# A change to a kernel

A Trainium2 kernel in raw Bass. Each change is traced through the code before it is run; then its result is given, and at the end why.

## The inputs

From the reference program:

~~~python
D_MODEL = 1024
BATCH = 1
SEQ = 128
DEPTH = 1
DEC_BATCH = 1
DEC_SEQ = 512
PAST_LEN = 128
GRID_W = 64
RMS_EPS = 1e-6
S5_WIDTH = D_MODEL // 2
S5_GROUP = 16
S5_GROUPS = S5_WIDTH // S5_GROUP
S5_STATE = 64
HG_HEADS = 4
HG_DK = 128
HG_DV = (D_MODEL // 2) // HG_HEADS
HG_WIDTH = HG_HEADS * HG_DV
HG_KW = HG_HEADS * HG_DK
HG_CHUNK = 64
N_EXPERTS = 16
N_GROUPS = 4
EXPERTS_PER_GROUP = N_EXPERTS // N_GROUPS
TOP_K = 2
D_FF = D_MODEL
MOE_BLOCK = 128
IN_COLS = S5_WIDTH + 3 * HG_KW + 2 * HG_WIDTH + 2 * D_MODEL
IN_SPLITS = (S5_WIDTH, S5_WIDTH + HG_KW, S5_WIDTH + 2 * HG_KW, S5_WIDTH + 3 * HG_KW,
             S5_WIDTH + 3 * HG_KW + HG_WIDTH, S5_WIDTH + 3 * HG_KW + 2 * HG_WIDTH,
             S5_WIDTH + 3 * HG_KW + 2 * HG_WIDTH + D_MODEL)
kernel_name = 'hybrid_s5_hgrn2_moe_diffusion_step'
~~~

The reference program's inputs, by name, type and shape:

~~~text
x_prompt: float32 [1, 128, 1024]
x_sample: float32 [1, 512, 1024]
state_s5_re: float32 [1, 1, 2, 32, 64]
state_s5_im: float32 [1, 1, 2, 32, 64]
state_hg: float32 [1, 1, 2, 4, 128, 128]
c: float32 [1, 1024]
c_ctx: float32 [1024]
w_ada: float32 [1, 1024, 6144]
b_ada: float32 [1, 6144]
norm1_w: float32 [1, 1024]
norm2_w: float32 [1, 1024]
w_in: float32 [1, 1024, 5120]
s5_lam_re: float32 [1, 2, 32, 64]
s5_lam_im: float32 [1, 2, 32, 64]
s5_log_step: float32 [1, 2, 32]
s5_b_re: float32 [1, 32, 64, 16]
s5_b_im: float32 [1, 32, 64, 16]
s5_c_re: float32 [1, 32, 16, 64]
s5_c_im: float32 [1, 32, 16, 64]
s5_d: float32 [1, 32, 16]
s5_w_glu: float32 [1, 512, 512]
s5_b_glu: float32 [1, 512]
hg_lb_logits: float32 [1, 2, 512]
hg_norm_w: float32 [1, 512]
w_br_s5: float32 [1, 512, 1024]
w_br_hg: float32 [1, 512, 1024]
w_out: float32 [1, 1024, 1024]
router_w: float32 [1024, 16]
router_b: float32 [16]
moe_w_gate: float32 [1, 16, 1024, 1024]
moe_w_up: float32 [1, 16, 1024, 1024]
moe_w_down: float32 [1, 16, 1024, 1024]
norm_f_w: float32 [1024]
~~~

## The kernel

This version passes the check below. Parts that the changes do not touch are left out, as marked.

~~~python
import itertools
import numpy as np
import concourse.bass as bass
from concourse import mybir
from contextlib import ExitStack
F32 = mybir.dt.float32
I32 = mybir.dt.int32
U8 = mybir.dt.uint8
ALU = mybir.AluOpType
ACT = mybir.ActivationFunctionType
AX = mybir.AxisListType
P = 128
D = 1024
KD = D // P
SAMPLE = 512
# ... lines 16 to 18 left out
CH = TOK // P
SCH = SAMPLE // P
EPS = 1e-6
BLK = 8
NB = TOK // BLK
# ... lines 24 to 29 left out
TWO_PI = 6.283185307179586
MAGIC = 12582912.0
HEADS = 4
LEVELS = 7
# ... lines 34 to 39 stand in the diff
X_ROWS = (NBLK + 2) * MB
Y_ROWS = NBLK * MB
DFF = 1024
KF = DFF // P
# ... lines 44 to 62 left out
CONST = {"ident": (0, 128), "ones": (128, 128), "before": (256, 128), "lower": (384, 16), "eps": (400, 1),
         "select": (402, 2), "ident32": (404, 32)}
CONST_COLS = 448
def hybrid_step(nc, x_t, x_rows, pos_rows, small, const, masks, stream, w_out, norm_f, hg_state, router_w,
                w_gate, w_up, w_down, y_rows, s5_new, hg_new):
    ctx = ExitStack()
    with ctx:
        def sem(name):
            return ctx.enter_context(nc.semaphore(name))
        base = nc.sbuf_base
        base = (base + 63) // 64 * 64
        def at(name, offset, shape, dt=F32):
            return nc.alloc_sbuf_tensor_at(name, shape, dt, offset=base + offset)
# ... lines 76 to 85 left out
        mask = put("masks", [P, SMALL_LEVELS, TILE], U8)
# ... lines 87 to 107 left out
        qs0 = top[0]
# ... lines 109 to 126 left out
        att_d = put("att_diagonal", [P, CH, HEADS, TILE])
# ... lines 128 to 132 left out
        mask_f = at("masks_f32", ff0 + 20480, [P, SMALL_LEVELS, TILE])
        rms = at("rms", qs0, [P, 2, HALF])
# ... lines 135 to 151 left out
        g_hg = at("g_out", qs0, [P, HEADS, TOK])
# ... lines 153 to 156 left out
        merged = at("merged", qs0, [P, KD, TOK])
        gates = at("gates", qs0 + 20480, [P, 2, 2, 2, HALF])
        mtmp = at("merge_tmp", qs0 + 30720, [P, 2, HALF])
        diag = at("row_diag", qs0 + 33280, [P, 2, 512])
        a2_row = at("scale2_row", pool0, [P, 2, D])
        b2_row = at("shift2_row", pool0 + 8192, [P, 2, D])
        wo = at("w_out_sb", pool0 + 30720, [P, KD, D])
        xp = at("x_and_pos", pool0 + 63488, [P, 2, 2, D])
        x2 = at("x2", small_end, [P, CH, D])
        g2_row = at("gate2_row", ring0, [P, 2, D])
        nf_row = at("norm_f_row", ring0 + 8192, [P, D])
        g1_row = at("gate1_row", gone, [P, 2, D])
        h2 = at("h2", qs0 + 20480, [P, CH, D])
        h2_t = [at(f"h2_t{c}", ring0 + 12288 + 4096 * (c % 3), [P, KD, P]) for c in range(CH)]
        zero = at("zero", end, [P, 512])
        pick = at("last_tokens", ring0 + 17408, [P, 2, CH, 2, MB])
        pick0 = at("first_tokens", ring0 + 22528, [P, CH, MB])
        pick_t = at("last_tokens_t", qs0, [P, 2, CH, P])
# ... lines 175 to 184 left out
        raw = at("router_raw", end + 7296, [P, CH, EXPERTS])
        part = at("router_parts", end + 7616, [P, 2, P])
        assert end + 7616 + 1024 <= top[0]
        rms2 = at("row_rms", gone + 24 * 320 + 2560 + 320, [P, 8 * CH])
# ... lines 189 to 195 stand in the diff
        silu = at("silu_tmp", qs0 + 8192, [P, 2, 256])
        acts = at("activations", qs0 + 10240, [P, 2, 256])
        y_last = at("y_last", qs0 + 12288, [P, 2, 2, 512])
        got = [at(f"gathered{i}", qs0 + 20480 + i * 4096, [P, D])[:, :] for i in range(4)]
        b_at = SMALL["b_re"][0]
        y_last_rows = y_last[:, :, :, :].rearrange("p u v n -> p (u v n)")
        stage = [at("staged0", end + 4096, [P, D])[:, :], sm[:, b_at:b_at + D], at("staged2", ring0 + 12288, [P, D])[:, :],
                 y_last_rows[:, 0:D], y_last_rows[:, D:2 * D], at("staged5", qs0 + 36864, [P, D])[:, :]] + got
        assert end + 8192 <= top[0] and len(stage) == STAGED and qs0 + 40960 <= end - 23 * 4096
        fin = [at(f"final{i}", pool0 + (10 + i) * 4096, [P, D]) for i in range(CH)]
        fsq = at("final_sq", pool0 + 15 * 4096, [P, D])
        ps = ctx.enter_context(nc.psum_tensor("ps", [P, 8, 512], F32))
        def pair(job):
            n = job % 3
            return ps[:, 2 * n:2 * n + 2, 0:HALF]
        def pair_flat(job):
            n = job % 3
            return ps[:, 2 * n:2 * n + 2, :]
        def bank(job):
            return ps[:, 6 + job % 2, :]
        u_dram = nc.dram_tensor("u_scratch", [4, P, BLK, NB], F32, kind="Internal").ap()
        g_dram = nc.dram_tensor("g_scratch", [GROUPS, GC, BLK, NB], F32, kind="Internal").ap()
        x_sorted = nc.dram_tensor("x_sorted", [X_ROWS, D], F32, kind="Internal").ap()
        y_sorted = nc.dram_tensor("y_sorted", [Y_ROWS, D], F32, kind="Internal").ap()
# ... lines 220 to 233 left out
        gu_in = [sem(f"gu_in{s}") for s in range(KF)]
        dn_in = [sem(f"dn_in{s}") for s in range(KF)]
# ... lines 236 to 241 left out
        gu_done = sem("gu_done")
# ... lines 243 to 261 left out
        states_ready = sem("states_ready")
        rw_in = sem("rw_in")
        rw_ready = sem("rw_ready")
# ... lines 265 to 271 stand in the diff
        got_in = [sem(f"got_in{s}") for s in range(CH)]
# ... lines 273 to 279 stand in the diff
        y_last_ready = sem("y_last_ready")
        summed = sem("summed")
        c_ready = sem("c_ready")
# ... lines 283 to 301 left out
        xt_copied = sem("xt_copied")
# ... lines 303 to 313 left out
        dest_ready = sem("dest_ready")
        logit_in = sem("logit_in")
        sel_ready = sem("sel_ready")
# ... lines 317 to 323 stand in the diff
        for name, count in (("ada1a", 2), ("ss1", 1), ("ada1b", 2), ("u", 4), ("v", 5), ("gt", 8), ("x", 8), ("ff", 4), ("fb_a", 2),
                            ("mid", 34), ("head", 9), ("gate", 12), ("h2t", 10)):
            A[name] = n
# ... lines 327 to 342 left out
        ident, ones = con("ident"), con("ones")
# ... lines 344 to 348 left out
        Y_ZERO = (EXPERTS - 2) * MB
# ... lines 350 to 383 left out
        def _(sp):
# ... lines 385 to 390 left out
            with sp.Fori(1, TILES // RING) as i:
                for s in range(RING):
                    sp.wait_ge(tile_used, i * RING + (s - RING + 1))
                    sp.dma_start(ring[:, s, :, :], stream[bass.ds(i * RING + s, 1), :, :, :]
# ... lines 395 to 406 left out
            def first_expert(slots):
                for n in slots:
                    f, kind = n // 3, n % 3
                    sp.dma_start(w_slot[n][:, :, :], (w_gate, w_up, w_down)[kind][0, f, :, :, :])\
# ... lines 411 to 426 left out
            def next_expert(n, staged):
                b = sp.value_load(rint[0:1, bass.ds(n + START, 1)], min_val=0, max_val=NBLK)
                e = sp.value_load(rint[0:1, bass.ds(n + EXPERT, 1)], min_val=0, max_val=EXPERTS - 1)
# ... lines 430 to 433 left out
            def load_staged(e, s):
                sp.dma_start(stage[s], (w_gate, w_up)[s % 2][bass.ds(e, 1), s // 2, :, :, :]
                             .rearrange("a p k c -> p (a k c)")).then_inc(stage_in[s], 16)
            def load_rest(b, e, staged):
                sp.wait_ge(gu_done, b * KF + (staged // 2 + 1))
                sp.sem_inc(gate_free, 1)
                for f in range(staged // 2, KF):
                    if f > staged // 2:
                        sp.wait_ge(gu_done, b * KF + (f + 1))
                    sp.dma_start(w_slot[3 * f][:, :, :], w_gate[bass.ds(e, 1), f, :, :, :]
                                 .rearrange("a p k c -> p (a k) c")).then_inc(gu_in[f], 16)
                    sp.dma_start(w_slot[3 * f + 1][:, :, :], w_up[bass.ds(e, 1), f, :, :, :]
# ... lines 446 to 450 left out
                for f in range(KF):
                    sp.wait_ge(down_done, b * KF + (f + 1))
                    sp.dma_start(w_slot[3 * f + 2][:, :, :], w_down[bass.ds(e, 1), f, :, :, :]
                                 .rearrange("a p k c -> p (a k) c")).then_inc(dn_in[f], 16)
            sp.wait_ge(act_took, h2_job("L", CH - 1) + 1)
            sp.wait_ge(route_ready, 1)
            first_b = sp.value_load(rint[0:1, START + 1:START + 2], min_val=0, max_val=NBLK)
            second = sp.value_load(rint[0:1, EXPERT + 1:EXPERT + 2], min_val=0, max_val=EXPERTS - 1)
# ... lines 459 to 467 stand in the diff
            with sp.Fori(2, EXPERTS - 1) as n:
                next_expert(n, STAGED)
            with sp.Fori(EXPERTS - 1, EXPERTS) as n:
# ... lines 471 to 485 left out
        def _(pool):
# ... lines 487 to 502 left out
            for r in range(0, X_ROWS, P):
                n = min(P, X_ROWS - r)
                pool.dma_start(x_sorted[r:r + n, :].rearrange("r (h d) -> r h d", h=2), bc(zero[0:n, :], 1, 2))\
# ... lines 506 to 537 left out
            for c in range(CH):
                for j in range(2):
                    pool.indirect_dma_start(out=x_sorted, out_offset=bass.IndirectOffsetOnAxis(ap=dest(c, j), axis=0),
                                            in_=h2[:, c, :], in_offset=None).then_inc(x_scattered, 16)
# ... lines 542 to 544 left out
            with pool.Fori(1, EXPERTS - 1) as n:
                b = pool.value_load(rint[0:1, bass.ds(n + START, 1)], min_val=0, max_val=NBLK)
                for s in range(STAGED):
# ... lines 548 to 550 left out
                    if s % 2 == 0:
                        pool.wait_ge(gu_done, b * KF + (f + 1))
# ... lines 553 to 560 left out
            for c in range(CH):
                if c >= 2:
                    pool.wait_ge(got_used, c - 1)
                for j in range(2):
                    pool.indirect_dma_start(out=got[2 * (c % 2) + j], out_offset=None, in_=y_sorted,
                                            in_offset=bass.IndirectOffsetOnAxis(ap=dest(c, j), axis=0))\
                        .then_inc(got_in[c], 16)
        @block.scalar
        def _(act):
# ... lines 570 to 577 left out
            def take(job, out, func, src=None, **kw):
                act.wait_ge(for_act, job + 1)
                nc.scalar.activation(out, pair(job) if src is None else src, func, **kw).then_inc(act_took, 1)
            def take_rows(job, out, count):
                take(job, out[:, 0:count * P], ACT.Copy, pair_flat(job)[:, 0, 0:count * P])
# ... lines 583 to 592 left out
            nc.scalar.activation(rms[:, :, :], pair(A["ss1"]), ACT.Ln, scale=1.0 / D, bias=eps).then_inc(rms_log, 1)
# ... lines 594 to 606 left out
            def halves(ap):
# ... lines 608 to 622 left out
            for n in range(8):
# ... lines 624 to 626 left out
                src = pair(job).rearrange("p a (i b) -> p a i b", b=NB)
# ... lines 628 to 631 left out
                nc.scalar.activation(xh[:, SB + 1:NB + 1, c0:c0 + 8].rearrange("p s (a i) -> p a i s", a=2), two,
                                     ACT.Copy).then_inc(act_took, 1)
            for m in range(4):
                take(A["ff"] + m, halves(ff[:, m, :]), ACT.Sigmoid)
            def take_fb(m):
                take(fb_job(m), halves(fb[:, m, :]), ACT.Sigmoid)
            def take_q(m):
                take(q_job(m), halves(q[:, m, :]), ACT.Silu)
# ... lines 640 to 646 left out
            def take_out_gate(i):
                take(mid_job("O", i), halves(g_hg[:, i, :]), ACT.Silu)
# ... lines 649 to 655 left out
            def join(level, pieces):
                half = 1 << level
                for p in pieces:
                    src, to = ((kd[0], k_both), (kd[1], k_both), (qd[0], q_both), (qd[1], q_both))[p]
# ... lines 660 to 663 left out
                    nc.scalar.activation(sides(to[level % 2], half)[side], sides(src, half)[side], ACT.Copy)\
                        .then_inc(both_ready, 1)
            def take_keys(d):
                for n in range(4):
# ... lines 668 to 670 left out
                    take(job, kd_t[:, n, :, :].rearrange("p h d -> p (h d)"), ACT.Copy, pair_flat(job)[:, 0, :])
# ... lines 672 to 743 left out
            def square2(c):
                act.wait_ge(x2_ready, c + 1)
                nc.scalar.activation(h2[:, c, :], x2[:, c, :], ACT.Square, accum_out=rms2[:, c:c + 1])\
                    .then_inc(ss2_sum, 1)
                act.wait_ge(ss2_sum, c + 1)
                nc.scalar.activation(rms2[:, 8 + c:9 + c], rms2[:, c:c + 1], ACT.Sqrt, scale=1.0 / D, bias=eps)\
                    .then_inc(ss2_ready, 1)
            def take_h2(c):
                job = h2_job("T", c)
                act.wait_ge(for_act, job + 1)
                nc.scalar.activation(h2_t[c][:, :, :].rearrange("p (a k) t -> p a k t", a=2),
                                     pair_flat(job).rearrange("p a (k t) -> p a k t", t=P), ACT.Copy)\
                    .then_inc(act_took, 1)
            def take_logit(c):
# ... lines 758 to 760 left out
                take(job, part[:, c % 2, :], ACT.Copy, pair_flat(job)[:, 0, 0:P])
# ... lines 762 to 773 left out
            square2(4)
            take_h2(4)
            take_logit(4)
# ... lines 777 to 800 stand in the diff
            with act.Fori(0, NBLK) as i:
                with act.If(i < last2):
# ... lines 803 to 812 stand in the diff
                        act.dma_start(y_sorted[bass.ds(i * MB, MB), 512 * half:512 * half + 512],
# ... lines 814 to 828 stand in the diff
            nc.scalar.activation(turned[:, 512:1024], ps[:, 5, :], ACT.Copy)
            nc.scalar.activation(turned[:, 1024:1280], ps[:, 6, 0:256], ACT.Copy).then_inc(pick_taken, 1)
            nc.scalar.activation(rms2[:, 32:33], eps, ACT.Sqrt)
            for c in range(CH):
# ... lines 833 to 836 left out
                nc.scalar.activation(rms2[:, 24 + c:25 + c], rms2[:, 16 + c:17 + c], ACT.Sqrt, scale=1.0 / D, bias=eps)\
                    .then_inc(fss_ready, 1)
        @block.vector
        def _(dve):
# ... lines 841 to 853 left out
            def pos_add():
                xs = x_tt[:, :, 0:SAMPLE].rearrange("p k (r c) -> p k r c", c=64)
                row = bc(par("pos_row").rearrange("p (k r) -> p k r", r=8), 3, 64)
                col = bc(par("pos_col").rearrange("p (k c) -> p k c", c=64), 2, 8)
                for k in range(4):
                    vec.tensor_tensor(xs[:, k, :, :], xs[:, k, :, :], row[:, k, :, :], ALU.add)
                    last = vec.tensor_tensor(xs[:, 4 + k, :, :], xs[:, 4 + k, :, :], col[:, k, :, :], ALU.add)
                last.then_inc(x_ready, 1)
            def norm2(c):
# ... lines 863 to 865 left out
                done(vec.scalar_tensor_tensor(h2[:, c, :], x2[:, c, :], rms2[:, 8 + c:9 + c], a2_row[:, cv, :],
                                                    ALU.mult, ALU.mult))
                vec.tensor_tensor(h2[:, c, :], h2[:, c, :], b2_row[:, cv, :], ALU.add).then_inc(h2_ready, 1)
# ... lines 869 to 947 left out
            def vectors(job, j0, count):
                dve.wait_ge(for_dve, job + 1)
                bias = bc(par("b_ada")[:, j0:j0 + count], 2, 2)
                src = bank(job)[:, 0:2 * count].rearrange("p (j v) -> p j v", v=2)
                took(vec.tensor_tensor(mod[:, j0:j0 + count, :], src, bias, ALU.add), job)
# ... lines 953 to 982 left out
            def take_kernels():
                for n in range(4):
                    job = V["k"] + n
                    dve.wait_ge(for_dve, job + 1)
                    src = bank(job).rearrange("p (j d c) -> p j d c", j=2, d=2)
# ... lines 988 to 1032 left out
            vec.nop().then_inc(scan_done, 1)
# ... lines 1034 to 1044 left out
            def gate_s5(m):
                dve.wait_ge(act_took, mid_job("G", m) + 1)
                out = y_s5[:, m, :].rearrange("p (b t) -> p t b", t=BLK)
                src = g_t[:, m, :].rearrange("p (t b) -> p t b", t=BLK)
                gate = sig_glu[:, :, :].rearrange("p a n -> p (a n)").rearrange("p (t b) -> p t b", t=BLK)
                vec.tensor_tensor(out, src, gate, ALU.mult).then_inc(glu_used, 1)
# ... lines 1051 to 1092 left out
            def take_tiles():
                for a, (c0, c1) in enumerate(TILE_CHUNKS):
                    job = att_job(f"N5{a}")
                    dve.wait_ge(for_dve, job + 1)
                    src = compact(job, c1 - c0)
# ... lines 1098 to 1102 left out
            def take_halves():
                for a, (c0, c1) in enumerate(HALF_CHUNKS):
                    job = att_job(f"N6{a}")
                    dve.wait_ge(for_dve, job + 1)
                    src = bank(job)[:, 0:(c1 - c0) * HEADS * 64].rearrange("p (n t) -> p n t", t=64)
# ... lines 1108 to 1112 left out
            def add_states(d):
                for n, c in enumerate(KV_CHUNKS[d]):
                    job = att_job(("KF", "KB")[d] + str(n))
                    dve.wait_ge(for_dve, job + 1)
                    src = bank(job).rearrange("p (h v) -> p h v", h=HEADS)
# ... lines 1118 to 1164 left out
            vec.nop().then_inc(y_s5_ready, 1)
# ... lines 1166 to 1180 left out
            vec.nop().then_inc(dec_ready, 1)
# ... lines 1182 to 1186 left out
            vec.nop().then_inc(att_ready, 1)
# ... lines 1188 to 1194 left out
            vec.nop().then_inc(states_ready, 1)
# ... lines 1196 to 1208 left out
            ROWS = ((g1_row, mod[:, 16:24, :]), (a2_row, scale2[:, :, :]), (b2_row, mod[:, 24:32, :]),
                    (g2_row, mod[:, 40:48, :]))
            def make_diag(n):
                src = ROWS[n // 4][1][:, 4 * (n % 2):4 * (n % 2) + 4, n // 2 % 2]
# ... lines 1213 to 1276 left out
            vec.nop().then_inc(raw_logit, 1)
# ... lines 1278 to 1325 left out
            note(vec.tensor_tensor(pick0[:, :, :], bc(par("count")[:, 0:MB], 1, CH), bc(tile3(N_POS)[:, :, 0], 2, MB),
                                   ALU.is_equal))
            settle()
            vec.tensor_tensor(pick0[:, :, :], pick0[:, :, :], bc(tile3(N_M)[:, :, 0], 2, MB), ALU.mult)\
                .then_inc(pick0_ready, 1)
            cnt, ov, inc, ob, start, after = (rt[:, n, 0:16] for n in (N_CNT, N_OV, N_INC, N_OB, N_START, N_AFTER))
            more = TOK // MB - 1
            over = rcmp[:, 0, 0:EXPERTS * more].rearrange("p (e j) -> p e j", e=EXPERTS)
            done(vec.tensor_scalar(ov, cnt, 1.0 / MB, None, ALU.mult))
# ... lines 1335 to 1351 left out
            done(vec.scalar_tensor_tensor(tile3(N_ROW), bc(start, 1, CH), float(MB), tile3(N_POS), ALU.mult, ALU.add))
# ... lines 1353 to 1378 left out
            done(vec.tensor_scalar(rt[:, N_D5, 10:11], ob[:, 0:1], float(-MB), float(2 * MB), ALU.mult, ALU.add))
            vec.nop().then_inc(route_ready, 1)
            slots = bc(par("count")[:, 0:MB], 1, CH)
            hit1, hit2 = (rcmp[:, j, :].rearrange("p (c t) -> p c t", c=CH) for j in range(2))
            def last_places():
                done(vec.tensor_tensor(rt[:, N_A, 0:10], rt[:, N_D5, 0:10],
                                       rt[:, N_D5, 10:11].broadcast_to((P, 10)), ALU.add))
                note(vec.tensor_scalar(rt[:, N_A, 10:20], rt[:, N_A, 0:10], float(-MB), None, ALU.add))
            def last_hits(u):
                settle()
                note(vec.tensor_tensor(hit1, slots, bc(rt[:, N_A, 10 * u:10 * u + 5], 2, MB), ALU.is_equal))
                done(vec.tensor_tensor(hit2, slots, bc(rt[:, N_A, 10 * u + 5:10 * u + 10], 2, MB), ALU.is_equal))
                note(vec.tensor_tensor(hit1, hit1, bc(rt[:, N_GS, 20:25], 2, MB), ALU.mult))
                note(vec.tensor_tensor(hit2, hit2, bc(rt[:, N_GS, 25:30], 2, MB), ALU.mult))
# ... lines 1393 to 1396 left out
            last2 = dve.value_load(rint[0:1, LAST2:LAST2 + 1], min_val=EXPERTS - 2, max_val=NBLK - 2)
            def add_gathered(n):
# ... lines 1399 to 1401 left out
                row = got[2 * (c % 2) + j]
                if part == 0:
                    dve.wait_ge(got_in[c], 32)
                if part < 2:
                    note(vec.scalar_tensor_tensor(row, row, rt[:, N_GS, 20 + 5 * j + c:21 + 5 * j + c],
# ... lines 1407 to 1409 left out
                note(vec.tensor_tensor(x2[:, c, :], x2[:, c, :], row, ALU.add))
                if part == 3:
                    settle()
                    vec.nop().then_inc(got_used, 1)
            def take_last(u, cv):
                for half in range(2):
                    rows = slice(MB * half, MB * half + MB)
                    last = vec.tensor_tensor(y_last[rows, u, cv, :], ps[rows, 4, :],
                                             g2_row[rows, cv, 512 * half:512 * half + 512], ALU.mult)
# ... lines 1419 to 1433 stand in the diff
            with dve.Fori(1, NBLK) as i:
                with dve.If(i < last2):
# ... lines 1436 to 1441 stand in the diff
                dve.nop()
            added = [0]
            def add_some(count):
                for _ in range(count):
                    add_gathered(added[0])
                    added[0] += 1
            for u, (ahead, beside, behind) in enumerate(((0, 0, 6), (3, 6, 5))):
# ... lines 1449 to 1457 stand in the diff
                take_last(u, 1)
                dve.wait_ge(y_last_ready, 2 * u + 2)
                vec.nop().then_inc(y_copied, 1)
            for c in range(CH):
                dve.wait_ge(summed, c + 1)
                vec.tensor_tensor(fin[c][:, :].rearrange("p (a n) -> p a n", a=2), ps[:, 2 * (c % 2):2 * (c % 2) + 2, :],
# ... lines 1464 to 1468 left out
        def _(pe):
            mm = nc.tensor.matmul
# ... lines 1471 to 1486 left out
            def project(job, t, used=1, by_row=False):
                act_bank(job)
                w = tile(t)
                for k in range(KD):
                    if by_row:
                        pe.wait_ge(h_ready, k + 1)
                    for a in range(2):
                        last = mm(pair(job)[:, a, :], w[:, k, :], h_t[:, k, a * HALF:(a + 1) * HALF],
# ... lines 1495 to 1499 left out
            def half_project(job, t, a, used=1):
                act_bank(job)
                w = tile(t)
                for k in range(KD):
                    last = mm(pair(job)[:, a, :], w[:, k, :], h_t[:, k, a * HALF:(a + 1) * HALF], start=(k == 0),
# ... lines 1505 to 1510 left out
            def ada(job, t0, count):
                act_bank(job)
                for j in range(count):
                    w = tile(t0 + j)
                    for k in range(KD):
                        rows = slice(32 * (k % 4), 32 * (k % 4) + 32)
                        last = mm(pair_flat(job)[rows, 0, j * P:(j + 1) * P], csil[:, k, :], w[:, k, :],
# ... lines 1518 to 1522 left out
            def select(job, raw, rows, j0, count):
                pe.wait_ge(act_took, raw + 1)
                for j in range(count):
                    last = mm(bank(job)[:, 2 * (j0 + j):2 * (j0 + j) + 2], rows[:, j * P:(j + 1) * P],
# ... lines 1527 to 1534 left out
            def outputs(c):
                job = V["o"] + c
                dve_bank(job)
                for h in range(HEADS):
                    out = bank(job)[:, h * P:(h + 1) * P]
                    last = mm(out, v[:, c, h * P:(h + 1) * P], att[:, c, h, :], start=True, stop=(c == SCH))
                    if c < SCH:
                        for d in range(2):
                            last = mm(out, st[:, d, c, h, :], qd[d][:, h, c * P:(c + 1) * P], start=False,
                                      stop=(d == 1))
                last.then_inc(for_dve, 1)
            def gate(n, halves=(0, 1)):
                for a in halves:
# ... lines 1548 to 1550 left out
            def square_sums(k0, k1):
                for k in range(k0, k1):
                    for a in range(2):
                        last = mm(pair(A["ss1"])[:, a, :], ones, x_sq[:, k, a * HALF:(a + 1) * HALF], start=(k == 0),
# ... lines 1555 to 1578 left out
            for c in range(CH):
                job = A["v"] + c
                act_bank(job)
                for m in range(4):
                    for k in range(KD):
                        last = mm(pair_flat(job)[:, 0, m * P:(m + 1) * P], h_t[:, k, c * P:(c + 1) * P],
# ... lines 1585 to 1589 left out
            for n in range(8):
# ... lines 1591 to 1594 left out
                for i in range(8):
                    last = nc.tensor.transpose(pair_flat(job)[:, i // 4, (i % 4) * P:(i % 4) * P + P],
                                               gpre[d][:, ri, 8 * half + i, :, :].rearrange("p s c -> p (s c)"), ident)
# ... lines 1598 to 1753 left out
            tile_products("D", k_sum, q)
# ... lines 1755 to 1776 left out
            across("N5", TILE_CHUNKS, TILE)
# ... lines 1778 to 1814 left out
            def spread(n):
# ... lines 1816 to 1818 left out
                mm(bank(job), ones, diag[:, n % 2, :], start=True, stop=True).then_inc(for_dve, 1)
            pe.wait_ge(y_s5_ready, 1)
            for m in range(KD):
                for w in range(2):
# ... lines 1823 to 1828 left out
                    for a in range(2):
                        job = br_job(2 * m + w, a)
                        dve_bank(job)
                        for k in range(4):
                            last = mm(bank(job)[:, 0:HALF], br[:, 4 * w + k, :], y[:, k, a * HALF:(a + 1) * HALF],
# ... lines 1834 to 1841 left out
            pe.nop().then_inc(tile_used, owed[0])
            def turn_h2(c):
# ... lines 1844 to 1846 left out
                for k in range(KD):
                    last = nc.tensor.transpose(pair_flat(job)[:, k // 4, (k % 4) * P:(k % 4 + 1) * P],
                                               x2[:, c, k * P:(k + 1) * P], ident)
                last.then_inc(for_act, 1)
            def logits(c):
# ... lines 1852 to 1855 left out
                for kk in range(2):
                    for g in range(4):
                        last = mm(pair_flat(job)[32 * g:32 * g + 32, 0, 0:P], rw_scaled[:, cv, 2 * g + kk, :],
                                  h2_t[c][:, 2 * g + kk, :], start=(kk == 0), stop=(kk == 1))
                last.then_inc(for_act, 1)
            def sums(c):
# ... lines 1862 to 1864 left out
                mm(bank(job)[:, 0:EXPERTS], part[:, c % 2, :], con("ident32")[:, 0:EXPERTS], start=True, stop=True)\
# ... lines 1866 to 1869 left out
            for k in range(KD):
                last = mm(bank(job)[:, 0:2 * EXPERTS], ones, rw_shift[:, k, :, :].rearrange("p v e -> p (v e)"),
# ... lines 1872 to 1875 left out
            for c in range(CH):
                for half in range(2):
                    job = wo_job(f"W{c}{half}")
                    dve_bank(job)
                    for k in range(KD):
                        last = mm(bank(job), merged[:, k, c * P:(c + 1) * P], wo[:, k, 512 * half:512 * half + 512],
# ... lines 1882 to 1900 left out
            job = V["prefix"]
            dve_bank(job)
            mm(bank(job)[:, 0:80], con("before"), rt[:, 5, :], start=True, stop=True)
# ... lines 1904 to 1913 stand in the diff
                    for w in range(2):
                        rows = w_slot[3 * s + w][:, :, :].rearrange("p k c -> p (k c)")
                        for g in range(2):
                            at_col = 512 * k2 + 256 * g
# ... lines 1918 to 1959 stand in the diff
                with pe.If(i < blocks):
                    e = pe.value_load(rint[0:1, bass.ds(i, 1)], min_val=0, max_val=EXPERTS - 1)
                    pe.wait_ge(xt_copied, i + 1)
                    for s in range(KF):
                        if s < STAGED // 2:
                            pe.wait_ge(slot_filled, e * STAGED + (2 * s + 2))
# ... lines 1966 to 1992 stand in the diff
            last.then_inc(pick_turned, 1)
            pe.wait_ge(pick_taken, 1)
            def add_last(c, u):
                cv = 0 if c < SCH else 1
                pe.wait_ge(y_last_ready, 2 * u + cv + 1)
                for half in range(2):
                    rows = slice(MB * half, MB * half + MB)
                    last = mm(ps[:, 2 * (c % 2) + half, :], pick_t[rows, u, c, :], y_last[rows, u, cv, :],
# ... lines 2001 to 2010 left out
def _tiles(w, n):
    k = w.shape[0] // P
    return w.reshape(k, P, n, P).transpose(2, 1, 0, 3)
def _constants():
# ... lines 2015 to 2018 left out
    cst[:, 384:400] = np.tril(np.ones((EPG, EPG)), -1).reshape(-1)
# ... lines 2020 to 2022 left out
    cst[:, 404:436] = np.tile(np.eye(TILE), (P // TILE, 1))
    masks = np.zeros((P, SMALL_LEVELS, TILE), np.float32)
    s, t = np.arange(P)[:, None] % TILE, np.arange(TILE)[None, :]
    for l in range(SMALL_LEVELS):
        half = 1 << l
        masks[:, l] = (s // (2 * half) == t // (2 * half)) & (s // half != t // half)
    return cst, masks
def _positions():
    quarter = D // 4
# ... lines 2032 to 2036 left out
    row, col = embed(SAMPLE // grid_w), embed(grid_w)
    full = np.concatenate([np.repeat(row, grid_w, axis=0), np.tile(col, (SAMPLE // grid_w, 1))], axis=-1)
    return row, col, full
def kernel(**inputs):
# ... lines 2041 to 2044 left out
    row, col, full = _positions()
    cst, masks = _constants()
    def by_state(x):
        return x.reshape(2, PAIRS, 2, STATE).transpose(2, 3, 0, 1).reshape(P, 32)
    def by_pair(x):
        return x.reshape(PAIRS, 2, STATE, GC).transpose(1, 2, 0, 3).reshape(P, PAIRS * GC)
    small = np.zeros((P, SMALL_COLS), np.float32)
    def fill(name, x):
        at, n = SMALL[name]
# ... lines 2054 to 2061 left out
    h0 = np.stack([by_state(a["state_s5_re"][0, 0]).reshape(P, 2, PAIRS),
                   by_state(a["state_s5_im"][0, 0]).reshape(P, 2, PAIRS)], axis=2)
    fill("h0", h0.reshape(P, SLOT))
    cvec = np.stack([a["c"][0], a["c_ctx"]], axis=1)
    fill("cvec", cvec.reshape(KD, P, 2).transpose(1, 0, 2).reshape(P, 16))
    fill("b_ada", a["b_ada"][0].reshape(48, P).T)
    fill("norm1", a["norm1_w"][0].reshape(KD, P).T)
    fill("norm2", a["norm2_w"][0].reshape(KD, P).T)
    fill("lb_logits", a["hg_lb_logits"][0].reshape(8, P).T)
    fill("hg_norm", a["hg_norm_w"][0].reshape(4, P).T)
    fill("b_glu", a["s5_b_glu"][0].reshape(4, P).T)
    sd = np.zeros((4, 32, 8), np.float32)
    sd[:, :GC, :] = a["s5_d"][0].reshape(4, 4, 2, GC).transpose(1, 3, 0, 2).reshape(4, GC, 8)
    fill("s5_d", sd.reshape(P, 8))
    fill("router_b", a["router_b"][None, :])
    fill("pos_row", row.T.reshape(4, P, 8).transpose(1, 0, 2).reshape(P, 32))
    fill("pos_col", col.T.reshape(4, P, 64).transpose(1, 0, 2).reshape(P, 256))
# ... lines 2079 to 2083 left out
    glu = glu.reshape(2, 2, P, 4, P).transpose(0, 2, 1, 3, 4).reshape(2, P, KD, P)
    br = np.concatenate([_tiles(a["w_br_s5"][0], KD), _tiles(a["w_br_hg"][0], KD)], axis=2)
    merge = np.stack([w_in[24:32], br, w_in[32:40]], axis=1).reshape(3 * KD, P, KD, P)
    mid = [ada[16:20], glu[0:1], ada[20:24], glu[1:2], ada[24:32], w_in[20:21], ada[32:36], w_in[21:22], ada[36:40],
# ... lines 2088 to 2094 stand in the diff
        "x_rows": x_all.reshape(CH, P, D),
        "pos_rows": full.reshape(SCH, P, D),
        "small": small,
        "const": cst,
        "masks": masks,
        "stream": stream,
        "w_out": a["w_out"][0].reshape(KD, P, D).transpose(1, 0, 2),
        "norm_f": a["norm_f_w"].reshape(1, D),
        "hg_state": a["state_hg"][0, 0],
# ... lines 2104 to 2110 stand in the diff
    arrays, args = {}, []
    for name, x in ins.items():
        x = np.ascontiguousarray(x)
        arrays["in_" + name] = x
# ... lines 2115 to 2119 left out
    y = np.asarray(r.results[0]["out_y_rows"]).reshape(TOK, D)
    s5 = np.asarray(r.results[0]["out_s5_new"]).reshape(2, STATE, 2, 2, PAIRS)
    s5 = s5.transpose(3, 2, 4, 0, 1).reshape(2, 2, GROUPS, STATE)
    hg = np.asarray(r.results[0]["out_hg_new"])
    return (y[SAMPLE:][None], y[:SAMPLE][None], s5[0][None, None], s5[1][None, None], hg[None, None])
~~~

## The check

Each version is built for the chip and then run in the instruction-level simulator with its race detector on. The run must end, and the outputs must be finite and agree with the reference within bounds. A version can fail by a data race, a semaphore race, a deadlock, NaN or inf, wrong values, a read of memory that it has not written, or a refusal by the build. The simulator fills memory that was never written with NaN and refuses most reads of bytes that still belong to an earlier tile.

## Change 1, to the kernel above

~~~diff
--- before.py
+++ after.py
@@ -34,6 +34,8 @@
 SMALL_LEVELS = 5
 TILE = 32
 EXPERTS, EGROUPS, EPG = 16, 4, 4
+FG = 4
+GW = D // FG
 MB = 64
 OVER = (2 * TOK - EXPERTS) // MB
 NBLK = EXPERTS + OVER
@@ -189,7 +191,7 @@
         rw = at("router_w_sb", gone + 24 * 320 + 2560 + 512, [P, KD, EXPERTS])
         assert gone + 24 * 320 + 2560 + 512 + 512 <= small_end
         w_slot = [at(f"expert_w{s}", end - s * 4096, [P, KD, P]) for s in range(3 * KF)]
-        x_blk = at("x_block", qs0, [P, 512])
+        x_blk = at("x_block", qs0, [P, 2, GW])
         x_blk_t = at("x_block_t", qs0 + 2048, [P, KD, MB])
         act_t = at("act_t", qs0 + 4096, [P, KF, MB])
         y_blk = at("y_block", qs0 + 6144, [P, 512])
@@ -265,7 +267,6 @@
         raw_logit = sem("raw_logit")
         x_blk_in = sem("x_blk_in")
         y_copied = sem("y_copied")
-        xt_done = sem("xt_done")
         y_stored = sem("y_stored")
         y_zeroed = sem("y_zeroed")
         blocks_done = sem("blocks_done")
@@ -273,7 +274,6 @@
         pick_ready = sem("pick_ready")
         pick0_ready = sem("pick0_ready")
         picked0 = sem("picked0")
-        picked0_copied = sem("picked0_copied")
         pick_turned = sem("pick_turned")
         pick_taken = sem("pick_taken")
         got_used = sem("got_used")
@@ -317,7 +317,6 @@
         c_zeroed = sem("c_zeroed")
         xs_ready = sem("xs_ready")
         prod_ready = sem("prod_ready")
-        act_turned = sem("act_turned")
         act_ready = sem("act_ready")
         n = 0
         A = {}
@@ -459,9 +458,9 @@
             for s in range(STAGED - 5):
                 load_staged(second, s)
             sp.wait_ge(x_scattered, 16 * 2 * CH)
-            sp.wait_ge(xt_done, 1)
-            for g in range(2):
-                sp.dma_start(x_blk[MB * g:MB * g + MB, :], x_sorted[MB:2 * MB, 512 * g:512 * g + 512]).then_inc(x_blk_in, 16)
+            for g in range(FG):
+                sp.dma_start(x_blk[TILE * g:TILE * g + TILE, :, :],
+                             x_sorted[MB:2 * MB, GW * g:GW * g + GW].rearrange("(h t) n -> t h n", h=2)).then_inc(x_blk_in, 16)
             for s in range(STAGED - 5, STAGED):
                 load_staged(second, s)
             load_rest(first_b, second, STAGED)
@@ -777,24 +776,15 @@
             nc.scalar.activation(rms2[:, 33:34], eps, ACT.Sigmoid)
             act.wait_ge(raw_logit, 1)
             nc.scalar.activation(rt[:, 0, :], raw[:, :, :].rearrange("p c e -> p (c e)"), ACT.Sigmoid).then_inc(logit_in, 1)
-            def copy_x():
-                nc.scalar.activation(x_blk_t[:, :, :].rearrange("p (g j) t -> p g j t", g=2),
-                                     ps[:, 6, :].rearrange("p (j g t) -> p g j t", j=4, g=2), ACT.Copy).then_inc(xt_copied, 1)
             act.wait_ge(zeroed, ZEROED)
             act.wait_ge(y_zeroed, 32)
             act.sem_inc(y_stored, 32)
-            act.wait_ge(picked0, 1)
-            nc.scalar.activation(x_blk[:, :], ps[:, 5, :], ACT.Copy).then_inc(picked0_copied, 1)
-            act.wait_ge(xt_done, 1)
-            copy_x()
             def take_gates(a):
                 nc.scalar.activation(silu[:, a, :], ps[:, 2 * a, 0:256], ACT.Silu).then_inc(silu_ready, 1)
-            def copy_act(a):
-                nc.scalar.activation(act_t[:, 4 * a:4 * a + 4, :].rearrange("p f t -> p (f t)"), ps[:, 5 + 2 * a, 0:256],
-                                     ACT.Copy).then_inc(act_ready, 1)
             def load_x(row):
-                for g in range(2):
-                    act.dma_start(x_blk[MB * g:MB * g + MB, :], x_sorted[bass.ds(row, MB), 512 * g:512 * g + 512])\
+                for g in range(FG):
+                    act.dma_start(x_blk[TILE * g:TILE * g + TILE, :, :],
+                                  x_sorted[bass.ds(row, MB), GW * g:GW * g + GW].rearrange("(h t) n -> t h n", h=2))\
                         .then_inc(x_blk_in, 16)
             act.wait_ge(route_ready, 1)
             last2 = act.value_load(rint[0:1, LAST2:LAST2 + 1], min_val=EXPERTS - 2, max_val=NBLK - 2)
@@ -803,10 +793,7 @@
                     for a in range(2):
                         act.wait_ge(gu_done, i * KF + (4 * a + 4))
                         take_gates(a)
-                        act.wait_ge(act_turned, i * 2 + (a + 1))
-                        copy_act(a)
-                    act.wait_ge(xt_done, i + 2)
-                    copy_x()
+                    act.wait_ge(xt_copied, i + 2)
                     load_x(i * MB + 2 * MB)
                     act.wait_ge(y_copied, i + 2)
                     for half in range(2):
@@ -814,15 +801,11 @@
                                       y_blk[MB * half:MB * half + MB, :]).then_inc(y_stored, 16)
                 act.nop()
             for u in range(2):
+                if u:
+                    act.wait_ge(prod_ready, last2 * 2 + 2)
                 for a in range(2):
                     act.wait_ge(gu_done, last2 * KF + (u * KF + 4 * a + 4))
                     take_gates(a)
-                    act.wait_ge(act_turned, last2 * 2 + (2 * u + a + 1))
-                    copy_act(a)
-                act.wait_ge(xt_done, last2 + (u + 2))
-                copy_x()
-                load_x(last2 * MB + (u + 2) * MB)
-            act.wait_ge(x_blk_in, last2 * 32 + 96)
             act.wait_ge(pick_turned, 1)
             turned = pick_t[:, :, :, :].rearrange("p u c t -> p (u c t)")
             nc.scalar.activation(turned[:, 0:512], ps[:, 7, :], ACT.Copy)
@@ -1419,15 +1402,35 @@
                 last.then_inc(y_last_ready, 1)
             def take_prod(a):
                 vec.tensor_tensor(acts[:, a, :], silu[:, a, :], ps[:, 2 * a + 1, 0:256], ALU.mult).then_inc(prod_ready, 1)
+            def turn_act(a):
+                for g in range(2):
+                    for h in range(2):
+                        for m in range(2):
+                            at_p, to_p = 2 * g + h, 2 * g + m
+                            last = vec.transpose(act_t[TILE * to_p:TILE * to_p + TILE, 4 * a:4 * a + 4, TILE * h:TILE * h + TILE],
+                                                 acts[TILE * at_p:TILE * at_p + TILE, a, P * m:P * m + P]
+                                                 .rearrange("p (k t) -> p k t", k=4))
+                last.then_inc(act_ready, 1)
+            def turn_x(src):
+                for h in range(2):
+                    last = vec.transpose(x_blk_t[:, :, TILE * h:TILE * h + TILE], src[:, h, :].rearrange("p (k t) -> p k t", k=KD))
+                last.then_inc(xt_copied, 1)
+            dve.wait_ge(picked0, 1)
+            turn_x(ps[:, 5, :].rearrange("p (h n) -> p h n", h=2))
             for a in range(2):
                 dve.wait_ge(silu_ready, a + 1)
                 take_prod(a)
+                dve.wait_ge(prod_ready, a + 1)
+                turn_act(a)
                 if a == 0:
                     last_places()
                 last_hits(a)
                 last_pick(a)
             settle()
             vec.nop().then_inc(pick_ready, 1)
+            dve.wait_ge(x_blk_in, 16 * FG)
+            dve.wait_ge(gu_done, KF)
+            turn_x(x_blk)
             dve.wait_ge(down_done, KF)
             dve.wait_ge(y_stored, 32)
             vec.tensor_copy(y_blk[:, :], ps[:, 4, :]).then_inc(y_copied, 1)
@@ -1436,6 +1439,11 @@
                     for a in range(2):
                         dve.wait_ge(silu_ready, i * 2 + (a + 1))
                         take_prod(a)
+                        dve.wait_ge(prod_ready, i * 2 + (a + 1))
+                        turn_act(a)
+                    dve.wait_ge(x_blk_in, i * (16 * FG) + 16 * FG)
+                    dve.wait_ge(gu_done, i * KF + KF)
+                    turn_x(x_blk)
                     dve.wait_ge(down_done, i * KF + KF)
                     dve.wait_ge(y_stored, i * 32 + 32)
                     vec.tensor_copy(y_blk[:, :], ps[:, 4, :]).then_inc(y_copied, 1)
@@ -1449,9 +1457,17 @@
                 add_some(ahead)
                 dve.wait_ge(silu_ready, last2 * 2 + (2 * u + 1))
                 take_prod(0)
+                dve.wait_ge(prod_ready, last2 * 2 + (2 * u + 1))
+                turn_act(0)
                 add_some(beside)
                 dve.wait_ge(silu_ready, last2 * 2 + (2 * u + 2))
                 take_prod(1)
+                dve.wait_ge(prod_ready, last2 * 2 + (2 * u + 2))
+                turn_act(1)
+                if u == 0:
+                    dve.wait_ge(x_blk_in, last2 * (16 * FG) + 16 * FG)
+                    dve.wait_ge(gu_done, last2 * KF + KF)
+                    turn_x(x_blk)
                 add_some(behind)
                 dve.wait_ge(down_done, last2 * KF + (u * KF + KF))
                 take_last(u, 0)
@@ -1904,10 +1920,6 @@
             mm(bank(job)[:, 80:160], ones, rt[:, 5, :], start=True, stop=True).then_inc(for_dve, 1)
             pe.wait_ge(h2_ready, CH)
             pe.wait_ge(pick0_ready, 1)
-            def turn_x():
-                for j in range(4):
-                    last = nc.tensor.transpose(ps[:, 6, j * P:(j + 1) * P], x_blk[:, j * P:(j + 1) * P], ident)
-                last.then_inc(xt_done, 1)
             def gates(s):
                 half, kp = s // 4, s % 4
                 for k2 in range(2):
@@ -1918,42 +1930,28 @@
                             last = mm(ps[MB * g:MB * g + MB, 2 * half + w, 0:256], x_blk_t[:, 2 * kp + k2, :],
                                       rows[:, at_col:at_col + 256], start=(kp == 0 and k2 == 0), stop=(kp == 3 and k2 == 1))
                 last.then_inc(gu_done, 1)
-            def turn_act(a):
-                for j in range(2):
-                    last = nc.tensor.transpose(ps[:, 5 + 2 * a, j * P:(j + 1) * P], acts[:, a, j * P:(j + 1) * P], ident)
-                last.then_inc(act_turned, 1)
             def down(f):
                 for half in range(2):
-                    last = mm(ps[MB * half:MB * half + MB, 4, :], act_t[:, 4 * (f // 4) + 2 * (f % 2) + f // 2 % 2, :],
+                    last = mm(ps[MB * half:MB * half + MB, 4, :], act_t[:, f, :],
                               w_slot[3 * f + 2][:, 4 * half:4 * half + 4, :].rearrange("p k c -> p (k c)"),
                               start=(f == 0), stop=(f == KF - 1))
                 last.then_inc(down_done, 1)
             pe.wait_ge(act_took, h2_job("L", CH - 1) + 1)
-            for c in range(CH):
-                for g in range(2):
-                    last = mm(ps[MB * g:MB * g + MB, 5, :], pick0[:, c, :], h2[:, c, 512 * g:512 * g + 512],
-                              start=(c == 0), stop=(c == CH - 1))
+            for h in range(2):
+                for c in range(CH):
+                    for g in range(FG):
+                        last = mm(ps[TILE * g:TILE * g + TILE, 5, GW * h:GW * h + GW], pick0[:, c, TILE * h:TILE * h + TILE],
+                                  h2[:, c, GW * g:GW * g + GW], start=(c == 0), stop=(c == CH - 1))
             last.then_inc(picked0, 1)
-            pe.wait_ge(picked0_copied, 1)
-            turn_x()
             pe.wait_ge(xt_copied, 1)
             for s in range(KF):
                 pe.wait_ge(gu_in[s], 32)
                 gates(s)
-                if s == 4:
-                    pe.wait_ge(prod_ready, 1)
-                    turn_act(0)
             for f in range(KF):
-                if f == 2:
-                    pe.wait_ge(prod_ready, 2)
-                    turn_act(1)
                 if f % 4 == 0:
                     pe.wait_ge(act_ready, f // 4 + 1)
                 pe.wait_ge(dn_in[f], 16)
                 down(f)
-                if f == KF - 2:
-                    pe.wait_ge(x_blk_in, 32)
-                    turn_x()
             pe.wait_ge(route_ready, 1)
             blocks = pe.value_load(rint[0:1, TOTAL:TOTAL + 1], min_val=EXPERTS, max_val=NBLK)
             with pe.Fori(1, NBLK) as i:
@@ -1966,27 +1964,15 @@
                         else:
                             pe.wait_ge(gu_in[s], e * 32 + 32)
                         gates(s)
-                        if s == 4:
-                            pe.wait_ge(prod_ready, i * 2 + 1)
-                            turn_act(0)
                     for f in range(KF):
-                        if f == 2:
-                            pe.wait_ge(prod_ready, i * 2 + 2)
-                            turn_act(1)
                         if f % 4 == 0:
                             pe.wait_ge(act_ready, i * 2 + (f // 4 + 1))
                         pe.wait_ge(dn_in[f], e * 16 + 16)
                         if f == 0:
                             pe.wait_ge(y_copied, i + 1)
-                        if f == KF // 2:
-                            pe.wait_ge(x_blk_in, i * 32 + 32)
                         down(f)
-                        if f == KF // 2:
-                            turn_x()
                 pe.nop()
             pe.wait_ge(pick_ready, 1)
-            pe.wait_ge(xt_copied, blocks + 1)
-            pe.nop()
             for n in range(2 * CH):
                 last = nc.tensor.transpose(ps[:, (7, 5, 6)[n // 4], (n % 4) * P:(n % 4 + 1) * P],
                                            pick[:, n // CH, n % CH, :, :].rearrange("p a t -> p (a t)"), ident)
@@ -2088,7 +2074,7 @@
            w_in[22:23], ada[40:44], w_in[23:24], ada[44:48]]
     stream = np.concatenate([ada[0:16], w_in[0:4], w_in[16:20], w_in[8:16], w_in[4:8]] + mid + [merge], axis=0)
     def expert_cols(w):
-        halves = w.reshape(EXPERTS, 4, 2, P, 2, 512).transpose(0, 4, 1, 3, 2, 5)
+        halves = w.reshape(EXPERTS, FG, KD, TILE, D).transpose(0, 2, 1, 3, 4).reshape(EXPERTS, 4, 2, P, 2, 512).transpose(0, 4, 1, 3, 2, 5)
         return np.ascontiguousarray(halves).reshape(EXPERTS, KF, P, KD, P)
     ins = {
         "x_t": x_all.T.reshape(KD, P, TOK).transpose(1, 0, 2),
@@ -2104,7 +2090,7 @@
         "router_w": a["router_w"].reshape(KD, P, EXPERTS).transpose(1, 0, 2),
         "w_gate": expert_cols(a["moe_w_gate"][0]),
         "w_up": expert_cols(a["moe_w_up"][0]),
-        "w_down": a["moe_w_down"][0].reshape(EXPERTS, KF, P, KD, P),
+        "w_down": a["moe_w_down"][0].reshape(EXPERTS, 2, FG, 4, TILE, D).transpose(0, 1, 3, 2, 4, 5).reshape(EXPERTS, KF, P, KD, P),
     }
     outs = {"y_rows": (CH, P, D), "s5_new": (P, SLOT), "hg_new": (2, HEADS, P, P)}
     nc = bacc.Bacc("TRN2", target_bir_lowering=False, num_devices=1)
~~~

### Trace

1. The diff, hunk by hunk.
- Constants: `FG = 4`, `GW = 256`.
- `x_blk` becomes `[P, 2, GW]`, the same 2048 bytes at `qs0`.
- Semaphores `xt_done`, `picked0_copied`, `act_turned` go.
- SP: four DMAs into `x_blk` for block 1 (x_blk_in +64); the `xt_done` wait goes.
- ACT: `copy_x`, `copy_act`, the x_blk copy and the tail loads go. `load_x` makes four DMAs. The loop waits on `xt_copied, i + 2`; the tail waits on `prod_ready`.
- DVE: `turn_act` (acts to act_t, act_ready) and `turn_x` (x_blk or bank 5 to x_blk_t, xt_copied) are added to block 0, the loop and the tail.
- PE: its transposes go, the picked0 matmuls are regrouped, `down` reads `act_t[:, f, :]`, and the closing `xt_copied` wait goes.
- Host: `expert_cols` and `w_down` are permuted.

2. x layout. The load puts token 32h+t, column 256g+n at partition 32g+t, `[h, n]`. A vector transpose works on 32×32 blocks, as the Trainium skill's VectorE page says. So `turn_x` gives x_blk_t[32g+r, k, 32h+c] = x[32h+c, 256g+32k+r]. On the host, `reshape(EXPERTS, FG, KD, TILE, D).transpose(0, 2, 1, 3, 4)` puts original row 256g+32k+r at 128k+32g+r. The following reshape makes k = 2kp+k2, which `gates` uses as `x_blk_t[:, 2 * kp + k2, :]`. These agree.

3. Act layout. Gates leave acts[64g+t, a, n] as ff column 512a+256g+n. `turn_act` reads partitions 32(2g+h), columns 128m+32k+r, and writes partition 32(2g+m)+r, index 4a+k, token 32h+c. With q = 2g+m the ff column is 512a+128q+32k+r. For g=1, h=0, m=1: source partitions 64 to 95, target 96 to 127, tokens 0 to 31; columns 128.. of group 1 are ff 512a+384.., and q=3 gives 384. `w_down.reshape(E, 2, FG, 4, TILE, D).transpose(0, 1, 3, 2, 4, 5)` yields row block f = 4a+k and partition 32q+r. `down(f)` pairs the same f. The sum over ff is complete.

4. Block 0 from bank 5. Output `ps[32g.., 5, 256h..]` takes `pick0[:, c, 32h..]` and `h2[:, c, 256g..]`. Does `start` at h=1, c=0 spoil h=0? The Trainium skill's PSUM page says that `first_mm` clears bits, not data, over the bank and the written quadrants. The h=0 groups have finished all five c by then, and the four g groups open together sit in four different quadrants. The values stand. DVE reads after `dve.wait_ge(picked0, 1)`.

5. Is the transpose legal? Source and target are fp32, shapes [128, 8, 32] or [32, 4, 32], both sides multiples of 32, with one tensor input. PSUM is only read, and VectorE may read it. Targets are in SBUF. The output step of 64 between blocks keeps each 32-run dense. The two-SBUF-input quadrant hazard needs two inputs, and here there is one. The skill does not say whether the builder limits the pattern's rank, and nothing printed shows a limit.

6. x_blk_in counts. SP gives 64 for block 1. ACT trip i loads block i+2. Block 0 on DVE waits 16·4 = 64. Trip 1 waits 128, supplied by ACT trip 0. Trip 10 waits 704 = 64·11, supplied through ACT trip 9. The tail waits last2·64+64, supplied through ACT trip last2−1, which loads block last2+1. No tail load is needed. Can mixed increments satisfy 64 early? ACT's first `load_x` follows `xt_copied` 2, which follows x_blk_in 64, so no. The later ones chain the same way.

7. x_blk and x_blk_t reuse. xt_copied is 1 after bank 5, 2 after block 0, i+2 after block i, and last2+2 in the tail. ACT overwrites x_blk only after `xt_copied, i + 2`, when block i+1 has been turned. DVE overwrites x_blk_t after `gu_done, i * KF + KF`, when all gates of block i have read it. PE block i waits `xt_copied, i + 1`; its last trip, last2+1, waits last2+2, which is reached. Removing SP's `xt_done` wait is harmless, since block 0 no longer uses x_blk. Old `merged` bytes at qs0 were read by the W matmuls, before the prefix job that `route_ready` follows.

8. act_t and acts. PE waits `act_ready` 2i+1, then 2i+2, and DVE supplies two per block. The read of acts follows `prod_ready` 2i+a+1. act_t is rewritten only after the prior block's `down_done` wait on DVE, or after `take_last` in the tail. Only the last transpose increments, and VectorE is strict FIFO.

9. PSUM reuse across blocks. Could gates of block i+1 write banks 0 to 3 while ACT or DVE still reads them? Gates need xt_copied i+2 (PE block i+1), posted by a turn_x behind both `prod_ready` waits, themselves behind `silu_ready`. Both readers have finished.

10. silu reuse. In the loop ACT waits y_copied before its next trip, after the products. Its i+2 needs one increment before block 0's copy; PE's passing `y_copied, i + 1` at block i implies the same hidden offset. In the tail the removed act_turned wait had covered u=1; now `prod_ready, last2 * 2 + 2` does: 2·last2 before the tail plus two from u=0.

11. Ending. ACT writes pick_t over qs0 to qs0+5120, which covers x_blk, x_blk_t and part of act_t. It waits pick_turned, which PE posts after every gate and down. Those followed the last turn_x and turn_act, and no DMA into x_blk is outstanding because DVE consumed all 64·(last2+1). Banks 5, 6, 7: the only late DVE reader is the first turn_x, before pick_ready. `add_last` into banks 0 to 3 follows pick_taken and the last downs, hence the last products.

12. Deadlock. DVE trip i waits for ACT's load from trip i−1, which needs only DVE's turn in trip i−1; ACT issues it ahead of its y_copied wait. PE block i+1 needs DVE's turn, which needs only gates of block i and the load. In the tail, turn_x precedes `add_some(behind)`, so PE may pass to block last2+1 even while DVE waits for gathers. SP's block 1 load needs x_scattered, whose pool work follows routing that DVE has already finished. No cycle appears.

13. DRAM order and sizes. ACT's reads of x_sorted follow SP's x_scattered wait through x_blk_in and xt_copied. Load shapes are (32, 2, 256) on both sides. No SBUF size grows.

14. Weighing. Layouts, counts and reuse all close. The riskiest new access is ACT's `load_x` overwriting x_blk, closed by `act.wait_ge(xt_copied, i + 2)`. The remaining doubt is builder acceptance of the three-dimensional fp32 block transposes, including the PSUM source. The forecast is a pass.

Verdict before the run: it passes the check (chance of passing: 84 in 100).

### Result

The version failed with a data race.

~~~text
RaceCondition: Single-core race (core 0)
WRITE(staged5_186) without proper synchronization with prior op READ(h2_124) which is PE instruction #2837, but this WRITE is only synchronized with PE instructions through #2800. The current op is SDMA packets on HWDGE queue of SP (qSPDynamicHW) engines 0,1,2,3,4,5,6,7,8,9,10,11,12,13,14,15 (#145 on engine 0).
Prior Instruction I-6596 :  PE Matmult out=[dt.float32@ps_set+2816:[[4096, 32], [1, 256]]] in=[dt.float32@h2_124_set+4096:[[5120, 128], [1, 256]], dt.float32@first_tokens_132_set+288:[[320, 128], [1, 32]]] start_tensor_calc=False stop_tensor_calc=True tile_size=(128, 32) tile_position=(0, 0) 
Current Instruction I-362 :  SP DMACopy out=[dt.float32@staged5_186_set:[[1024, 128], [1, 1024]], R64[SP_bcreg0_lo:SP_bcreg0_hi]] in=[dt.float32@in_w_up_set:R[SP_tmp_354][[1024, 128], [1, 1024]], R64[SP_bcreg0_lo:SP_bcreg0_hi]] queue=qSPDynamicHW mode=Copy oob_is_err=True cce_op=AluOpType.bypass single_packet=False ant_dge_precooked=True  update:S[stage_in5]+=16
~~~

## Trying a fix

SP's DMA into `staged5` (`stage_in5`) can overwrite `h2` while PE matmul #2837 reads it; SP has synchronized with PE only through #2800. `staged5` starts at `qs0 + 36864`; `h2` starts at `qs0 + 20480`, and its chunk 4 lies 4*4096 bytes on, at the same address. The matmul is the bank 5 product with c=4, h=1, g=0: element offsets 4096, 288 and 2816 agree.

Dropping `sp.wait_ge(xt_done, 1)` set it off: that turn followed the old picked0 products. Step 7 considered only `x_blk`. Slots 6 to 9, `got`, cover `h2` chunks 0 to 3 and share the slip. SP needs PE's `picked0`, posted by the last product. Waiting at the old place protects all five loads; a DVE-based wait on `xt_copied` would order more than needed.

~~~diff
--- before.py
+++ after.py
@@ -459,4 +459,5 @@
                 load_staged(second, s)
             sp.wait_ge(x_scattered, 16 * 2 * CH)
+            sp.wait_ge(picked0, 1)
             for g in range(FG):
                 sp.dma_start(x_blk[TILE * g:TILE * g + TILE, :, :],
~~~

The wait puts every bank 5 matmul before the loads into slots 5 to 9, so their reads of `h2` are finished. `picked0` rises once, to 1, and DVE's wait consumes nothing. PE posts it without needing block 1 or these staged weights, so no cycle appears. No space changes. A pass is likely; the remaining risk is a later fault in the new transposes or their layout, which the race may have hidden. Chance of passing: 84 in 100.

The patched version passed the check.

The pass confirms that `picked0` closes the reported race and that no fault behind it shows in the check; the patched version was not run on a chip. The wait orders more than needed: it holds the `x_blk` loads too, whose bytes lie below `h2`; by the printed lines a place just above the second `load_staged` loop would do. "Step 7 considered only `x_blk`" is false: it also checked `merged`. "Every bank 5 matmul" is too wide: the `pick` transposes write bank 5 later.

## Why change 1 failed

The deciding rule is that engines synchronize only through semaphores, as the Trainium skill's overview page says, so SP's DMA into `h2` needed a wait on SP that implies PE's reads have ended. Before the change `xt_done` came behind `picked0_copied`, and so behind the pick. One increment on the last pick matmul covers the earlier ones, as the TensorE page says that matmuls complete in program order. On a chip, block 0 could take expert weights for token rows if the load came early; not run.

The trace in hindsight. Step 7 went wrong: "Removing SP's `xt_done` wait is harmless, since block 0 no longer uses x_blk." It assumed that the wait guarded only the `x_blk` loads just below it. SP issues in order, so the wait also held back `for s in range(STAGED - 5, STAGED):` with its `load_staged(second, s)`, and all that follows. Setting the printed `stage` offsets beside those of `h2` would have shown the overlap, which the patched version still has and now orders.

Step 13 used the `x_scattered` wait for the DRAM order and did not ask who else reads `h2`. Step 11 followed the overlays of `qs0` only up to 5120 bytes. Step 14's claim that reuse closes is therefore false, because the staged slots were never visited. Its choice of ACT's `load_x` as the riskiest access and of builder acceptance as the remaining doubt also missed the staged loads. The layout and `x_blk_in` counts in steps 2, 3 and 6 recount correctly.

To carry over. When a change removes a semaphore wait from a queue that issues DMAs, list everything later on that queue up to the next wait that implies the same ordering, and all work that relied on the wait through a semaphore posted after it. Compare the bytes that each item writes with those that other engines or DMAs may still read or write, and the bytes that it reads with those that they may still write.
